# A change to a kernel

A Trainium2 kernel in Tile. Each change is traced through the code before it is run; then its result is given, and at the end why.

## The inputs

From the reference program:

~~~python
D_MODEL = 1024
BATCH = 1
SEQ = 2048
DEPTH = 1
CONV_CH = D_MODEL
CONV_K = 3
GMLP_CH = D_MODEL
GMLP_GROUPS = 8
GMLP_GROUP_CH = GMLP_CH // GMLP_GROUPS
CHUNK = 128
MEM_LEN = 256
XA_HEADS = 4
XA_HEAD_DIM = D_MODEL // XA_HEADS
XA_WIDTH = XA_HEADS * XA_HEAD_DIM
N_BRANCH = 3
W_IN_SIZES = (CONV_CH, CONV_CH, CONV_CH, GMLP_CH, GMLP_CH, XA_WIDTH, N_BRANCH * D_MODEL)
W_IN_COLS = sum(W_IN_SIZES)
W_IN_SPLITS = tuple(int(s) for s in np.cumsum(W_IN_SIZES)[:-1])
N_EXPERTS = 32
TOP_K = 4
D_FF = D_MODEL
SWIGLU_LIMIT = 7.0
SWIGLU_ALPHA = 1.702
LN_EPS = 1e-5
DEEPNORM_ALPHA = (2 * DEPTH) ** 0.25
DEEPNORM_BETA = (8 * DEPTH) ** -0.25
kernel_name = "hybrid_conv_gmlp_xattn_moe_deepnorm"
_first_inputs = setup_inputs
_narrow_inputs = setup_inputs
~~~

The reference program's inputs, by name, type and shape:

~~~text
x: float32 [1, 2048, 1024]
mem: float32 [1, 256, 1024]
w_in: float32 [1, 1024, 9216]
b_gate: float32 [1, 3072]
conv_w: float32 [1, 3, 1024]
gmlp_ws: float32 [1, 8, 128, 128]
gmlp_b: float32 [1, 8, 128]
gmlp_ln_g: float32 [1, 1024]
gmlp_ln_b: float32 [1, 1024]
mem_ln_g: float32 [1, 1024]
mem_ln_b: float32 [1, 1024]
w_kv: float32 [1, 1024, 2048]
w_conv_proj: float32 [1, 1024, 1024]
w_gmlp_proj: float32 [1, 1024, 1024]
w_xa_proj: float32 [1, 1024, 1024]
w_out: float32 [1, 1024, 1024]
ln1_g: float32 [1, 1024]
ln1_b: float32 [1, 1024]
w_router: float32 [1, 1024, 32]
b_router: float32 [1, 32]
w_gate_up: float32 [1, 32, 1024, 2048]
b_gate_up: float32 [1, 32, 2048]
w_down: float32 [1, 32, 1024, 1024]
b_down: float32 [1, 32, 1024]
ln2_g: float32 [1, 1024]
ln2_b: float32 [1, 1024]
~~~

## The kernel

This version passes the check below. Parts that the changes do not touch are left out, as marked.

~~~python
from contextlib import ExitStack
import concourse.bass as bass
import concourse.tile as tile
from concourse import mybir
from concourse.bass import ds
from concourse.masks import make_identity
from concourse._compat import with_exitstack
F32 = mybir.dt.float32
F32R = mybir.dt.float32r
BF16 = mybir.dt.bfloat16
I32 = mybir.dt.int32
U32 = mybir.dt.uint32
# ... lines 13 to 15 left out
PSUM = bass.MemoryType.PSUM
P = 128
D = 1024
KT = D // P
SEQ = 2048
TC = 512
NCHUNK = SEQ // TC
# ... lines 23 to 28 left out
UC = 256
NU = D // UC
# ... lines 31 to 33 left out
DUMMY = P
NROW = SEQ + DUMMY
LW = 32
LU = SEQ // P + 1
LSH = 12
NBLK = SEQ * TOPK // P + NE
CAPS = (552, 532, 476, 460, 416, 372, 344, 332, 324, 308, 304, 300, 288, 284, 272, 260,
        216, 212, 208, 196, 188, 188, 184, 176, 176, 160, 112, 104, 96, 80, 64, 52)
HALF = NE // 2
ORDER = tuple(r for i in range(HALF) for r in (NE - 1 - i, i))
COL_CB, COL_CC, COL_CH, COL_GU, COL_GV, COL_Q, COL_G = (i * D for i in range(7))
class Kern:
    def __init__(self, ctx, tc, a, out, dbg=None):
        self.ctx, self.tc, self.nc, self.a, self.out, self.dbg = ctx, tc, tc.nc, a, out, dbg or {}
        self.items = []
        self.bg = []
        self.scat = None
    def split(self, hi, lo, src):
# ... lines 52 to 58 stand in the diff
            self.nc.sync.dma_start(raw, src.rearrange("(k p) c -> p k c", p=P))
        return raw
    def half_unit(self):
        i, self.nhalf = self.nhalf, (self.nhalf + 1) % self.whalves
        wp, tag, bufs = (self.wp, "", 3) if i < 3 else (self.wp2, "2", self.whalves - 3)
        hi = wp.tile([P, KT // 2, UC], F32R, tag="whi" + tag, name="whi", bufs=bufs)
        lo = wp.tile([P, KT // 2, UC], F32R, tag="wlo" + tag, name="wlo", bufs=bufs)
        return hi, lo
    def split_half(self, raw, q):
        hi, lo = self.half_unit()
        self.split(hi, lo, raw[:, q * 4 : q * 4 + 4, :])
        return hi, lo
    def item(self, src, pe, epi=None, split=None):
        self.items.append((src, pe, epi, split or self.split_half))
    def run_items(self):
        items, self.items = self.items, []
        n = len(items)
        raws, parts = {}, {}
        wi = [i for i in range(n) if items[i][0] is not None]
        nl = ns = 0
        def load(upto):
            nonlocal nl
            while nl < min(upto, len(wi)):
                raws[wi[nl]] = self.load_unit(items[wi[nl]][0])
                nl += 1
# ... lines 84 to 102 stand in the diff
                self.bg.pop(0)()
            if items[i][2] is not None:
                items[i][2](ps)
    def mm_ch(self, parts, xh, xl, n, name="mm"):
        ps = self.pp.tile([P, 2, 512], F32, tag="mm", name=name)
        te = self.nc.tensor
        for q in range(2):
            hi, lo = parts[q]
            for ct in range(2):
                cs = slice(ct * P, ct * P + P)
                for k in range(4):
# ... lines 114 to 117 left out
                    te.matmul(o, hi[:, k, cs], xh[:, kk, :], start=first, stop=False)
                    te.matmul(o, hi[:, k, cs], xl[:, kk, :], start=False, stop=False)
                    te.matmul(o, lo[:, k, cs], xh[:, kk, :], start=False, stop=last)
        return ps
    def mm_tok(self, parts, xh, xl, name="mt"):
        ps = self.pp.tile([P, TT, UC], F32, tag="mm", name=name)
        te = self.nc.tensor
        for q in range(2):
            hi, lo = parts[q]
            for t in range(TT):
                tsl = slice(t * P, t * P + P)
# ... lines 129 to 137 left out
    def rstd(self, pool, v, n, name):
        ve = self.nc.vector
        hv = pool.tile([P, n], F32, tag=f"hv{n}", name="hv_" + name, bufs=2)
        ve.tensor_scalar(hv, v, EPS, None, ALU.add)
# ... lines 142 to 144 left out
        ve.tensor_scalar(y.bitcast(I32), s.bitcast(I32), -1.0, float(0x5F3759DF), ALU.mult, ALU.add)
        ve.tensor_scalar(hv, hv, -0.5, None, ALU.mult)
        for _ in range(3):
            ve.tensor_tensor(s, y, y, ALU.mult)
            ve.tensor_tensor(s, s, hv, ALU.mult)
            ve.scalar_tensor_tensor(y, s, 1.5, y, ALU.add, ALU.mult)
        return y
    def ln_stats(self, pool, x, mv, name):
        ve = self.nc.vector
# ... lines 154 to 157 left out
    def ln_affine(self, x, mean, rs, g, b):
        ve = self.nc.vector
        ve.scalar_tensor_tensor(x, x, mean, g, ALU.subtract, ALU.mult)
        ve.scalar_tensor_tensor(x, x, rs, b, ALU.mult, ALU.add)
# ... lines 162 to 165 left out
        self.bgate = cp.tile([P, 3 * KT], F32, name="bgate")
        self.convw = cp.tile([P, 3, KT], F32, name="convw")
        self.gam = cp.tile([P, KT], F32, name="gam")
        self.bet = cp.tile([P, KT], F32, name="bet")
        for j in range(3):
            nc.gpsimd.dma_start(self.convw[:, j, :], a["conv_w"][0, j].rearrange("(k p) -> p k", p=P), allow_slow_non_contiguous=True)
        nc.gpsimd.dma_start(self.bgate, a["b_gate"][0].rearrange("(k p) -> p k", p=P), allow_slow_non_contiguous=True)
        nc.gpsimd.dma_start(self.gam, a["gmlp_ln_g"][0].rearrange("(k p) -> p k", p=P), allow_slow_non_contiguous=True)
        nc.gpsimd.dma_start(self.bet, a["gmlp_ln_b"][0].rearrange("(k p) -> p k", p=P), allow_slow_non_contiguous=True)
# ... lines 175 to 181 stand in the diff
        self.ident = self.cp.tile([P, P], F32, name="ident")
# ... lines 183 to 188 stand in the diff
            self.pp = c2.enter_context(tc.tile_pool(name="pp", bufs=3, space=PSUM))
            self.pt = c2.enter_context(tc.tile_pool(name="pt", bufs=2, space=PSUM))
            self.wst = pa.tile([P, 2, KT, P], F32R, name="wst")
            self.b2 = pa.tile([P, KT, P], F32, name="b2")
            self.halo = pa.tile([P, KT, 2], F32, name="halo")
            self.bst = pa.tile([3 * NE, D], F32R, name="bst")
            self.gtt = pa.tile([3 * NE, TC], F32R, name="gtt")
            self.wr = pa.tile([P, KT, 2, NE], F32R, name="wr")
            self.brt = pa.tile([P, NE], F32, name="brt")
# ... lines 198 to 207 left out
            while self.bg:
                self.bg.pop(0)()
        with ExitStack() as c3:
            self.moe(c3)
# ... lines 212 to 217 left out
    def tr_psum(self, name):
        return self.pt.tile([P, 512], F32, tag="tr", name=name)
    def load_x(self, c):
        self.xm = self.pa.tile([P, TT, D], F32, tag="big", name="xm")
        for t in range(TT):
            row = c * TC + t * P
            self.nc.gpsimd.dma_start(self.xm[:, t, :], self.a["x"][0, row : row + P, :])
    def x_transpose(self, k):
        pt = self.tr_psum("xT")
        for t in range(TT):
            self.nc.tensor.transpose(pt[:, t * P : t * P + P], self.xm[:, t, k * P : k * P + P], self.ident)
        self.split(self.xh[:, k, :], self.xl[:, k, :], pt)
    def setup_tasks(self):
        nc, a, pa = self.nc, self.a, self.pa
        te, ve, se, gp = nc.tensor, nc.vector, nc.scalar, nc.gpsimd
        S = {}
        def load_mem():
            S["m"] = pa.tile([P, TT, D], F32, tag="Bh", name="mr")
            gp.dma_start(S["m"][:, 0:2, :], a["mem"][0].rearrange("(t p) d -> p t d", p=P))
# ... lines 237 to 244 left out
        def mem_tr():
            mt = pa.tile([P, 2, KT, MEM], F32R, tag="M", name="memT")
            self.mth, self.mtl = mt[:, 0], mt[:, 1]
            for k in range(0, KT, 2):
                pt = self.tr_psum("mT")
                for j in range(2):
                    for t in range(2):
                        te.transpose(pt[:, j * MEM + t * P : j * MEM + t * P + P], S["m"][:, t, (k + j) * P : (k + j) * P + P], self.ident)
                self.split(self.mth[:, k : k + 2, :], self.mtl[:, k : k + 2, :], pt.rearrange("p (j m) -> p j m", j=2))
# ... lines 254 to 256 left out
        def load_ws():
            S["w"] = pa.tile([P, KT, P], F32, tag="t4", name="wsr", bufs=2)
            gp.dma_start(S["w"], a["gmlp_ws"][0].rearrange("g t s -> t g s"))
            gp.affine_select(S["w"], S["w"], [[0, KT], [-1, P]], ALU.is_ge, 0.0, base=0, channel_multiplier=1)
            wrt = S["wr"] = pa.tile([P, KT, NE], F32, tag="u", name="wrt", bufs=1)
            gp.dma_start(wrt, a["w_router"][0].rearrange("(k p) e -> p k e", p=P))
            self.bcast_row(self.brt, a["b_router"][0])
        def ws_tr():
            self.split(self.wr[:, :, 0, :], self.wr[:, :, 1, :], S["wr"])
            S["f"] = pa.tile([P, KT, P], F32, tag="t4", name="wsf", bufs=2)
            for g in range(0, KT, 4):
                pt = self.tr_psum("wsT")
                for j in range(4):
                    te.transpose(pt[:, j * P : j * P + P], S["w"][:, g + j, :], self.ident)
                se.activation(S["f"][:, g : g + 4, :], pt.rearrange("p (g t) -> p g t", g=4), AF.Copy)
            self.split(self.wst[:, 0], self.wst[:, 1], S["f"])
            S["gb"] = pa.tile([P, KT, P], F32, tag="acc", name="gb")
            gp.dma_start(S["gb"], a["gmlp_b"][0].rearrange("g t -> (g t)").partition_broadcast(P))
        def ws_sum():
            ones = pa.tile([P, P], F32, tag="u", name="ones", bufs=1)
            ve.memset(ones, 1.0)
            for g in range(0, KT, 4):
                pr = self.tr_psum("rs")
                te.matmul(pr, ones, S["f"][:, g : g + 4, :].rearrange("p g t -> p (g t)"), start=True, stop=True)
                for j in range(4):
                    ve.scalar_tensor_tensor(self.b2[:, g + j, :], pr[:, j * P : j * P + P], self.bet[:, g + j : g + j + 1], S["gb"][:, g + j, :], ALU.mult, ALU.add)
        def load_bias():
            bd = S["bd"] = pa.tile([3 * NE, D], F32, tag="t4", name="bd", bufs=2)
            for i in range(3):
                gp.dma_start(bd[i * NE : i * NE + NE, :], a["b_down"][0])
        def bias():
            bd = S["bd"]
            se.activation(self.bst, bd, AF.Copy)
            mid = slice(NE, 2 * NE)
            bl = pa.tile([3 * NE, D], F32, tag="t4", name="bl", bufs=2)
# ... lines 292 to 294 left out
    def setup_items(self):
        nc, a, pa = self.nc, self.a, self.pa
        te, se = nc.tensor, nc.scalar
# ... lines 298 to 302 left out
        for which in range(2):
            for j in range(NU):
                c0 = which * D + j * UC
                self.item(a["w_kv"][0][:, c0 : c0 + UC], lambda w: self.mm_ch(w, self.mth, self.mtl, MEM), kv_epi(which, j))
        wq = {}
        def q_tr(h):
            def pe(raws):
                raw = raws[0]
                t = wq[h] = pa.tile([P, 2, 2, D], F32R, tag=("big", "M")[h % 2], name="wqT")
                for d in range(2):
                    for c4 in range(2):
                        pt = self.tr_psum("wqT")
                        for j in range(4):
                            te.transpose(pt[:, j * P : j * P + P], raw[:, c4 * 4 + j, d * P : d * P + P], self.ident)
                        cs = slice(c4 * 512, c4 * 512 + 512)
                        self.split(t[:, 0, d, cs], t[:, 1, d, cs], pt)
# ... lines 319 to 321 left out
        def q_mm(h):
            t = wq.pop(h)
            for c4 in range(2):
                stage = pa.tile([P, 4, HD], F32, tag="t4", name="mstage", bufs=2)
                for c2 in range(2):
                    ps = self.pp.tile([P, 2, 512], F32, tag="mm", name="mq")
                    for j in range(2):
                        c = c4 * 4 + c2 * 2 + j
                        o = ps[:, j, :HD]
                        cs = slice(c * P, c * P + P)
                        for d in range(2):
                            kk = 2 * h + d
                            te.matmul(o, t[:, 0, d, cs], self.kth[:, kk, :], start=d == 0, stop=False)
                            te.matmul(o, t[:, 0, d, cs], self.ktl[:, kk, :], start=False, stop=False)
                            te.matmul(o, t[:, 1, d, cs], self.kth[:, kk, :], start=False, stop=d == 1)
                    se.activation(stage[:, c2 * 2 : c2 * 2 + 2, :], ps[:, :, :HD], AF.Copy, scale=HD ** -0.5)
                nc.gpsimd.dma_start(self.md[c4 * 512 : c4 * 512 + 512, h * HD : h * HD + HD].rearrange("(k p) c -> p k c", p=P), stage)
        for h in range(HEADS):
            self.item(a["w_in"][0][:, COL_Q + h * HD : COL_Q + h * HD + HD], q_tr(h), None, split=lambda raw, q: raw)
        def v_pe(j):
            def pe(parts):
                for h2 in range(2):
                    stage = pa.tile([P, 4, UC], F32, tag="t4", name="vstage", bufs=2)
                    hi, lo = parts[h2]
                    for hh in range(2):
                        h = 2 * h2 + hh
                        ps = self.pp.tile([P, 2, 512], F32, tag="mm", name="mvv")
                        for mt in range(2):
                            o = ps[:, mt, :UC]
                            ms = slice(mt * P, mt * P + P)
# ... lines 352 to 357 left out
                        se.activation(stage[:, 2 * hh : 2 * hh + 2, :], ps[:, :, :UC], AF.Copy)
                    nc.gpsimd.dma_start(self.vd[h2 * 512 : h2 * 512 + 512, j * UC : j * UC + UC].rearrange("(k p) c -> p k c", p=P), stage)
# ... lines 360 to 362 left out
        for j in range(NU):
            self.item(a["w_xa_proj"][0][:, j * UC : j * UC + UC], v_pe(j))
    def routing_init(self):
        nc, tc, cp = self.nc, self.tc, self.cp
        gp, ve = nc.gpsimd, nc.vector
        self.lists = tc.dram_tile([NE * P * LW, 2], I32, name="lists")
        pa = self.pa
        lt = pa.tile([P, NE // 2, LU, 2], I32, tag="t4", name="lt", bufs=2)
        gp.memset(lt, 0.0)
        gp.iota(lt[:, :, :, 0], [[0, NE // 2], [0, LU]], base=SEQ, channel_multiplier=1)
        lv = self.lists.rearrange("(e p t) w -> p e (t w)", e=NE, p=P)
        for h in range(2):
            gp.dma_start(lv[:, h * NE // 2 : (h + 1) * NE // 2, : 2 * LU], lt.rearrange("p e t w -> p e (t w)"))
# ... lines 376 to 382 stand in the diff
        self.ones_b = cp.tile([P, P], BF16, name="ones_b")
        ve.memset(self.ones_b, 1.0)
        gp.affine_select(self.lower, self.ones_b, [[1, P]], ALU.is_gt, 0.0, base=0, channel_multiplier=-1)
        self.pad = cp.tile([P, 1], F32, name="pad")
        self.cum = cp.tile([P, NE], F32, name="cum")
        ve.memset(self.cum, 0.0)
    def router(self, t, th, tl):
        nc = self.nc
        te, ve = nc.tensor, nc.vector
# ... lines 392 to 401 left out
        ve.tensor_tensor(lg, ps[:, :NE], self.brt, ALU.add)
        ve.tensor_tensor(lg, ps[:, NE : 2 * NE], lg, ALU.add)
# ... lines 404 to 406 left out
        ve = self.nc.vector
# ... lines 408 to 411 left out
    def route_tasks(self, c, ts):
        nc, sm = self.nc, self.sm
        te, ve, se, gp = nc.tensor, nc.vector, nc.scalar, nc.gpsimd
        n, t0 = len(ts), ts[0]
        sl = slice(t0, t0 + n)
        S = {}
        def choose():
            gt = S["gt"] = sm.tile([P, n, TOPK], F32, tag="gt", name="gt")
            ve.tensor_tensor(gt, self.v8[:, sl, :TOPK], self.v8[:, sl, 0:1].to_broadcast([P, n, TOPK]), ALU.subtract)
            se.activation(gt, gt, AF.Exp)
# ... lines 422 to 431 left out
            ve.tensor_reduce(sel, eq.rearrange("p t k e -> p t e k"), AX.X, ALU.add)
            ve.tensor_copy(selb, sel.rearrange("p t e -> p (t e)"))
            for t in range(n):
                ve.tensor_copy(cumb[:, t * NE : t * NE + NE], self.cum)
                ve.tensor_tensor(self.cum, self.cum, sel[:, t, :], ALU.add)
        def place():
            eq, gt = S["eq"], S["gt"]
            ps = self.tr_psum("pos")
# ... lines 440 to 447 left out
            ve.tensor_reduce(pf, pq, AX.X, ALU.add)
# ... lines 449 to 455 left out
            ve.tensor_reduce(sg, gt, AX.X, ALU.add)
# ... lines 457 to 459 left out
            gp.iota(ent[:, :, :, 0], [[P, n], [0, TOPK]], base=c * TC + t0 * P, channel_multiplier=1)
            for t in range(n):
                for k in range(TOPK):
                    gp.memset(self.pad, 0.0)
                    i = gp.indirect_dma_start(
                        out=self.lists[:], out_offset=bass.IndirectOffsetOnAxis(ap=dst[:, t, k : k + 1], axis=0),
                        in_=ent[:, t, k, :], in_offset=None)
                    if self.scat is not None:
# ... lines 468 to 475 left out
            ve.tensor_reduce(g, pq.rearrange("p t k e -> p t e k"), AX.X, ALU.add)
            se.activation(gs[:, :, 0, :].bitcast(F32R), g, AF.Copy)
            ve.tensor_copy(gs[:, :, 1, :], gs[:, :, 0, :])
            ve.tensor_tensor(gs[:, :, 2, :], g, gs[:, :, 0, :], ALU.subtract)
        def spread():
            gs = S["gs"]
            pt = self.tr_psum("gT")
            for t in range(n):
                te.transpose(pt[: 3 * NE, t * P : t * P + P], gs[:, t].rearrange("p h e -> p (h e)"), self.ident)
            se.activation(self.gtt[:, t0 * P : (t0 + n) * P], pt[: 3 * NE, : n * P], AF.Copy)
        return [choose, place, spread]
    def yacc_init(self, c, t, r):
        nc = self.nc
        for q in range(2):
            ps = self.tr_psum("gb")
            nc.tensor.matmul(ps, self.gtt[:, t * P : t * P + P], self.bst[:, q * 512 : q * 512 + 512], start=True, stop=True)
# ... lines 492 to 498 stand in the diff
        cp = self.cp
        cb = sm.tile([P, NE], BF16, tag="cb", name="cb")
        ve.tensor_copy(cb, self.cum)
        ps = self.tr_psum("cnt")
        te.matmul(ps[:, :NE], self.ones_b, cb, start=True, stop=True)
        cnt = cp.tile([P, NE], F32, name="cnt")
        ve.tensor_copy(cnt, ps[:, :NE])
        key = cp.tile([P, NE], F32, name="key")
        ve.tensor_scalar(key, cnt, float(NE), None, ALU.mult)
# ... lines 508 to 511 left out
        ve.tensor_reduce(col[:, 0:1], tmp, AX.X, ALU.add)
        ve.tensor_tensor(tmp, cnt[:NE, :], self.ident[:NE, :NE], ALU.mult)
        ve.tensor_reduce(col[:, 1:2], tmp, AX.X, ALU.add)
        ve.tensor_scalar(tmp, key[:NE, :], col[:, 0:1], None, ALU.is_gt)
        ve.tensor_reduce(col[:, 2:3], tmp, AX.X, ALU.add)
        onehot = cp.tile([NE, NE], F32, name="onehot")
        ve.tensor_scalar(onehot, self.iota_e[:NE, :], col[:, 2:3], None, ALU.is_equal)
        lhs = cp.tile([NE, NE], F32, name="rlhs")
        ve.memset(lhs, 0.0)
        gp.iota(lhs[:, 0:1], [[0, 1]], base=0, channel_multiplier=1, allow_small_or_imprecise_dtypes=True)
        self.iota_c = lhs[:, 0:1]
        pe = self.tr_psum("eid")
        te.matmul(pe[:NE, :NE], lhs, onehot, start=True, stop=True)
        self.eid = cp.tile([1, NE], I32, name="eid")
# ... lines 526 to 540 stand in the diff
            if i == 0:
                e.fetch()
                for t in range(e.T):
# ... lines 544 to 560 stand in the diff
        caps = cp.tile([NE, NE], F32, name="caps")
        for r in range(NE):
            gp.memset(caps[:, r : r + 1], float(CAPS[r]))
        v = cp.tile([NE, 8], F32, name="ov")
        vi = cp.tile([NE, 2], I32, name="ovi")
        vb = cp.tile([NE, 2], BF16, name="ovb")
        cap, over, base, top, off = (v[:, i : i + 1] for i in range(5))
        ve.tensor_tensor(caps, caps, self.onehot, ALU.mult)
        ve.tensor_reduce(cap, caps, AX.X, ALU.add)
        ve.tensor_tensor(over, self.rcol[:, 1:2], cap, ALU.subtract)
        ve.tensor_scalar(over, over, 0.0, float(P - 1), ALU.max, ALU.add)
# ... lines 572 to 579 left out
        ve.tensor_tensor(top, base, over, ALU.add)
        ve.tensor_scalar(off, base, float(-P), None, ALU.mult)
        ve.tensor_tensor(off, off, cap, ALU.add)
        blk = cp.tile([NE, NBLK], F32, name="blk")
        gp.iota(blk, [[1, NBLK]], base=0, channel_multiplier=0, allow_small_or_imprecise_dtypes=True)
# ... lines 585 to 588 left out
        ve.tensor_scalar(mk[:, 1, :], blk, float(P), off, ALU.mult, ALU.add)
# ... lines 590 to 593 left out
        pt = self.tr_psum("ovt")
        te.matmul(pt[:, : 3 * NBLK], ones, mk.rearrange("e a b -> e (a b)"), start=True, stop=True)
        self.tabs = cp.tile([P, NBLK], F32, name="tabs")
        self.tabe = cp.tile([P, NBLK], I32, name="tabe")
        ve.tensor_copy(self.tabs, pt[:, NBLK : 2 * NBLK])
        ve.tensor_copy(self.tabe, pt[:, 2 * NBLK : 3 * NBLK])
        tot = cp.tile([1, 2], F32, name="tot")
        toti = cp.tile([1, 1], I32, name="toti")
        ve.tensor_reduce(tot[:, 0:1], pt[0:1, :NBLK], AX.X, ALU.add)
        ve.tensor_copy(toti, tot[:, 0:1])
        self.iota_p = cp.tile([P, 1], F32, name="iota_p")
# ... lines 605 to 632 stand in the diff
                e.gate_epi(ps, j)
            elif kind == "u":
                e.up_epi(ps, j)
            else:
                e.down_epi(ps, j)
        self.item((e, kind, j), pe, epi)
    def final(self, c4):
        nc, a = self.nc, self.a
        ve, se, gp = nc.vector, nc.scalar, nc.gpsimd
        pf = c4.enter_context(self.tc.tile_pool(name="pf", bufs=1))
        g = pf.tile([P, D], F32, name="ln2g")
        b = pf.tile([P, D], F32, name="ln2b")
        self.bcast_row(g, a["ln2_g"][0])
        self.bcast_row(b, a["ln2_b"][0])
# ... lines 647 to 653 stand in the diff
            rs = self.rstd(pf, mv[:, :, 1], G, "2")
            nm = pf.tile([P, G], F32, tag="nm", name="nm", bufs=2)
            ve.scalar_tensor_tensor(nm, mv[:, :, 0], -1.0, rs, ALU.mult, ALU.mult)
            for t in range(G):
                se.activation(y[:, t, :], y[:, t, :], AF.Identity, bias=nm[:, t : t + 1], scale=rs[:, t : t + 1])
                ve.tensor_tensor(y[:, t, :], y[:, t, :], g, ALU.mult)
                gp.tensor_tensor(y[:, t, :], y[:, t, :], b, ALU.add)
                row = (t0 + t) * P
                nc.scalar.dma_start(self.out[0, row : row + P, :], y[:, t, :])
class Chunk:
    def __init__(self, k, c):
        self.k, self.c = k, c
    def wcol(self, base, j):
        return self.k.a["w_in"][0][:, base + j * UC : base + j * UC + UC]
# ... lines 668 to 671 left out
    def emit(self, nxt):
        k, c = self.k, self.c
        a = k.a
        last = nxt is None
        if c == 0:
            early, late = k.setup_tasks()
            k.bg += early
# ... lines 679 to 681 left out
        for j in range(1, NU):
            for w in ("cc", "ch", "cb"):
                self.conv_item(w, j)
        if c == 0:
            k.item(None, lambda w: k.bg.extend(late))
            k.setup_items()
        for j in range(NU):
            k.item(self.wcol(COL_GV, j), self.zt, self.gv_epi(j))
        self.projections(0, a["w_conv_proj"][0], "y", range(NU))
        for j in range(NU):
# ... lines 692 to 694 left out
        self.projections(1, a["w_gmlp_proj"][0], "gm", range(NU))
        self.projections(2, k.vd, "pr", range(NU - 2))
        self.gate_item(2, NU - 2)
        self.gate_item(2, NU - 1)
        if not last:
            self.proj_item(2, k.vd, "pr", NU - 2, lambda: nxt.transposes(range(0, KT // 2)))
            self.proj_item(2, k.vd, "pr", NU - 1, lambda: nxt.transposes(range(KT // 2, KT)))
            nxt.conv_item("cc", 0)
            nxt.conv_item("ch", 0)
            for j in range(NU):
                k.item(a["w_out"][0][:, j * UC : j * UC + UC], lambda w: k.mm_tok(w, *self.mg), self.out_epi(j))
        else:
            self.wo = [None] * NU
            self.proj_item(2, k.vd, "pr", NU - 2)
            self.wo_item(0)
            self.wo_item(1)
            self.proj_item(2, k.vd, "pr", NU - 1)
# ... lines 712 to 723 left out
    def ch_epi(self, j):
        k, pa, ve, se = self.k, self.k.pa, self.k.nc.vector, self.k.nc.scalar
        def epi(ps):
            self.acc = pa.tile([P, 2, TC], F32, tag="acc", name="acc")
            for ct in range(2):
# ... lines 729 to 734 left out
                se.activation(acc, u[:, 2:], AF.Copy, scale=k.convw[:, 2, kk : kk + 1])
                ve.scalar_tensor_tensor(acc, u[:, 1 : TC + 1], k.convw[:, 1, kk : kk + 1], acc, ALU.mult, ALU.add)
                ve.scalar_tensor_tensor(acc, u[:, 0:TC], k.convw[:, 0, kk : kk + 1], acc, ALU.mult, ALU.add)
        return epi
    def cb_epi(self, j):
        k, ve = self.k, self.k.nc.vector
# ... lines 741 to 749 left out
    def gv_epi(self, j):
        k = self.k
        def epi(ps):
            if j == 0:
                self.gv = k.pa.tile([P, TT, D], F32, tag="big", name="gv")
            k.nc.scalar.activation(self.gv[:, :, j * UC : j * UC + UC], ps, AF.Gelu_apprx_tanh)
            if j == NU - 1:
                k.bg += [lambda t=t: self.gv_ln(t) for t in range(TT)]
        return epi
    def gv_ln(self, t):
        k, ve = self.k, self.k.nc.vector
# ... lines 761 to 768 left out
    def gate_item(self, b, j):
        self.k.item(self.wcol(COL_G + b * D, j), self.zx, self.gate_epi(b, j))
    def proj_item(self, b, w, src, j, extra=None):
# ... lines 772 to 777 left out
        k.item(w[:, j * UC : j * UC + UC], pe, self.proj_epi(b, j))
# ... lines 779 to 795 left out
    def proj_epi(self, b, j):
        k, ve = self.k, self.k.nc.vector
        def epi(ps):
# ... lines 799 to 803 left out
            for ct in range(2):
# ... lines 805 to 809 left out
                else:
                    ve.tensor_tensor(g, ps[:, ct, :], g, ALU.mult)
                    ve.tensor_tensor(m, m, g, ALU.add)
                if b == 2:
                    k.split(self.mg[0][:, kk, :], self.mg[1][:, kk, :], m)
            if b == 2 and j == NU - 1:
                self.r = k.pa.tile([P, TT, D], F32, tag="M", name="r")
                k.nc.gpsimd.dma_start(self.r, k.a["x"][0, self.c * TC : self.c * TC + TC].rearrange("(t p) d -> p t d", p=P))
                self.lw = k.pa.tile([P, 2, D], F32, tag="big", name="lw")
# ... lines 819 to 821 left out
    def gu_pe(self, j):
        k, te = self.k, self.k.nc.tensor
        def pe(w):
            ps = self.zx(w)
            fs = []
            for ct in range(2):
                g = 2 * j + ct
                f = k.tr_psum("f")
                gs = slice((g % 4) * P, (g % 4) * P + P)
# ... lines 831 to 836 left out
                fs.append(f)
            return ps, fs
        return pe
    def gu_epi(self, j):
        k, ve, se = self.k, self.k.nc.vector, self.k.nc.scalar
        def epi(r):
# ... lines 843 to 846 left out
            se.activation(gs, ps, AF.Gelu_apprx_tanh)
            for ct in range(2):
                kk = 2 * j + ct
                t = k.pa.tile([P, TT, P], F32, tag="u", name="ft", bufs=1)
                ve.scalar_tensor_tensor(
                    t, fs[ct].rearrange("p (n t) -> p n t", n=TT), k.gam[:, kk : kk + 1],
                    k.b2[:, kk : kk + 1, :].to_broadcast([P, TT, P]), ALU.mult, ALU.add)
# ... lines 854 to 857 left out
    def sc_epi(self, h):
        k, ve, se = self.k, self.k.nc.vector, self.k.nc.scalar
        def epi(ps):
            if h == 0:
                self.p = k.pa.tile([P, TT, D], F32, tag="big", name="probs")
# ... lines 863 to 865 left out
            for t in range(TT):
                se.activation(self.p[:, t, h * HD : h * HD + HD], ps[:, t, :], AF.Exp, bias=nm[:, t : t + 1], accum_out=sm[:, t : t + 1])
# ... lines 868 to 871 left out
            k.bg.append(lambda: self.p_tr(h))
        return epi
    def p_tr(self, h):
# ... lines 875 to 877 left out
        for mt in range(2):
            kk = 2 * h + mt
            pt = k.tr_psum("pT")
            for t in range(TT):
                k.nc.tensor.transpose(pt[:, t * P : t * P + P], self.p[:, t, kk * P : kk * P + P], k.ident)
            k.split(self.pr[0][:, kk, :], self.pr[1][:, kk, :], pt)
# ... lines 884 to 889 left out
    def out_epi(self, j):
        k, ve = self.k, self.k.nc.vector
        def epi(ps):
            r = self.r[:, :, j * UC : j * UC + UC]
            ve.scalar_tensor_tensor(r, r, ALPHA, ps, ALU.mult, ALU.add)
            if j == NU - 1:
# ... lines 896 to 900 left out
                for t in range(TT + 1):
                    k.bg.append(lambda t=t: norm(t))
                    if t < TT:
                        k.bg.append(lambda t=t: self.x1_tr(t))
                k.bg += k.route_tasks(self.c, range(TT))
                for h in range(2):
                    k.bg.append(lambda h=h: [k.yacc_init(self.c, t, self.r) for t in (2 * h, 2 * h + 1)])
        return epi
    def wo_item(self, j):
        k = self.k
        def split(raw, q):
# ... lines 912 to 918 left out
            else:
                self.x1s = k.slot("B")
                hi, lo = (p[:, : KT // 2, UC:] for p in self.x1s)
            k.split(hi, lo, raw[:, q * 4 : q * 4 + 4, :])
            self.wo[j] = self.wo[j] or []
            self.wo[j].append((hi, lo))
            return hi, lo
        k.item(k.a["w_out"][0][:, j * UC : j * UC + UC], lambda w: None, None, split=split)
    def last_pe(self, t):
        k, te = self.k, self.k.nc.tensor
        def pe(_):
            ps = k.pp.tile([P, NU, UC], F32, tag="mm", name="lo")
            xh, xl = self.mg
            tsl = slice(t * P, t * P + P)
            for q in range(2):
                for j in range(NU):
# ... lines 935 to 950 left out
    def last_epi(self, t):
        k, ve = self.k, self.k.nc.vector
        def epi(ps):
            r = self.r[:, t, :]
            ve.scalar_tensor_tensor(r, r, ALPHA, ps.rearrange("p j c -> p (j c)"), ALU.mult, ALU.add)
# ... lines 956 to 971 left out
    def ln1(self, t):
# ... lines 973 to 978 left out
        row = self.c * TC + t * P
        k.nc.gpsimd.dma_start(k.x1d[row : row + P, :], x)
    def x1_tr(self, t):
# ... lines 982 to 984 left out
            if not last:
                self.x1s = k.slot("B")
            self.x1t = {}
        x = self.r[:, t, :]
        i = t % 2 if last else t
        h, l = self.x1t[t] = tuple(p[:, :, i * P : i * P + P] for p in self.x1s)
        for kk in range(0, KT, 4):
            pt = k.tr_psum("x1T")
            for j in range(4):
# ... lines 994 to 1000 stand in the diff
        self.T = -(-C // P)
        self.m = C - (self.T - 1) * P
        self.half = self.m <= P // 2
        self.F = (self.T - 1) * P if self.half else C
        self.mw = self.m if self.T == 1 else max(self.m, 97)
        self.FW = self.F if self.half else (self.T - 1) * P + self.mw
        self.two = C < 256
# ... lines 1008 to 1013 stand in the diff
        self.biases()
        self.lst = k.sm.tile([P, SEQ // P, 2], I32, tag="lst", name="lst", bufs=3)
        src = k.lists.rearrange("(e p t) w -> e p (t w)", e=NE, p=P)[ds(self.reg, 1), :, : 2 * (LU - 1)]
        nc.sync.dma_start(self.lst.rearrange("p t w -> p (t w)"), src.rearrange("a p x -> (a p) x"))
    def biases(self):
# ... lines 1019 to 1025 stand in the diff
        k, nc = self.k, self.k.nc
        ve = nc.vector
        self.reg = nc.sync.value_load(k.tabe[0:1, ds(i, 1)], min_val=0, max_val=NE - 1)
        self.biases()
        dst = k.sm.tile([P, 1], I32, tag="odst", name="odst")
        pi = k.sm.tile([P, 1], I32, tag="opi", name="opi")
        ph = k.sm.tile([P, 1], I32, tag="oph", name="oph")
        st = k.sm.tile([P, 1], F32, tag="ost", name="ost")
        ve.tensor_copy(st, k.tabs[:, ds(i, 1)])
        ve.tensor_copy(dst, k.tabe[:, ds(i, 1)])
        ve.tensor_tensor(st, st, k.iota_p, ALU.add)
# ... lines 1037 to 1039 left out
        self.lst = k.sm.tile([P, 1, 2], I32, tag="olst", name="olst")
        nc.gpsimd.indirect_dma_start(
            out=self.lst[:, 0, :], out_offset=None, in_=k.lists[:],
            in_offset=bass.IndirectOffsetOnAxis(ap=dst[:], axis=0))
    def src(self, kind, j):
        a = self.k.a
        if kind == "d":
            w = a["w_down"][0][ds(self.reg, 1), :, j * UC : j * UC + UC]
        else:
            c0 = (kind == "u") * D + j * UC
            w = a["w_gate_up"][0][ds(self.reg, 1), :, c0 : c0 + UC]
# ... lines 1051 to 1053 left out
    def gather(self, t):
        k, nc = self.k, self.k.nc
        m = self.rows(t)
        xg = self.xg[t] = k.px.tile([P, D], F32, tag="xg", name="xg", bufs=2)
        nc.gpsimd.indirect_dma_start(
            out=xg[:m, :], out_offset=None, in_=k.x1d[:],
            in_offset=bass.IndirectOffsetOnAxis(ap=self.lst[:m, t, 0:1], axis=0))
    def prep(self, t):
        k, nc = self.k, self.k.nc
        m = self.rows(t)
        xg = self.xg.pop(t)
        for h in range(0, KT, 4):
            pt = k.tr_psum("xsT").rearrange("p (j t) -> p j t", j=4)
            for j in range(4):
                nc.tensor.transpose(pt[:, j, :m], xg[:m, (h + j) * P : (h + j) * P + P], k.ident[:m, :m])
            cs = slice(t * P, t * P + m)
            k.split(self.xs[:, h : h + 4, 0, cs], self.xs[:, h : h + 4, 1, cs], pt[:, :, :m])
    def up(self, parts, kind, j):
        k, te = self.k, self.k.nc.tensor
        C, xs = self.C, self.xs
        pss = [k.pp.tile([P, 2, 512], F32, tag="mm", name="up") for _ in self.sub]
        for q in range(2):
            hi, lo = parts[q]
            for (s0, s1), ps in zip(self.sub, pss):
                for ct in range(2):
                    cs = slice(ct * P, ct * P + P)
                    for kk in range(4):
                        kg = q * 4 + kk
                        first, last = kg == 0, kg == KT - 1
                        if self.two:
                            o = ps[:, ct, : 2 * C]
                            xv = xs[:, kg, :, :].rearrange("p h c -> p (h c)")
                            te.matmul(o, hi[:, kk, cs], xv, start=first, stop=False)
                            te.matmul(ps[:, ct, :C], lo[:, kk, cs], xs[:, kg, 0, :], start=False, stop=last)
                        else:
                            o = ps[:, ct, : s1 - s0]
                            te.matmul(o, hi[:, kk, cs], xs[:, kg, 0, s0:s1], start=first, stop=False)
                            te.matmul(o, hi[:, kk, cs], xs[:, kg, 1, s0:s1], start=False, stop=False)
                            te.matmul(o, lo[:, kk, cs], xs[:, kg, 0, s0:s1], start=False, stop=last)
        return pss
    def biased(self, t, ps, ct, b, hi_lim, lo_lim, n):
        ve, se = self.k.nc.vector, self.k.nc.scalar
        C = self.C
        if self.two:
            se.activation(t, ps[:, ct, C : 2 * C], AF.Identity, bias=b)
            ve.tensor_tensor(t, ps[:, ct, :C], t, ALU.add)
            if lo_lim is None:
# ... lines 1101 to 1103 left out
        else:
            ve.tensor_scalar(t, ps[:, ct, :n], b, hi_lim, ALU.add, ALU.min)
    def gate_epi(self, pss, j):
        k, se = self.k, self.k.nc.scalar
        X2 = k.px.tile([P, 2, self.C], F32, tag="X", name="X")
        self.X = []
        for (s0, s1), ps in zip(self.sub, pss):
            n = s1 - s0
            X = X2[:, :, s0:s1]
            for ct in range(2):
                b = self.bgu[:, 2 * j + ct : 2 * j + ct + 1]
                self.biased(X[:, ct, :n], ps, ct, b, LIMIT, None, n)
            se.activation(X[:, :, :n], X[:, :, :n], AF.Gelu_apprx_sigmoid)
            self.X.append(X)
    def up_epi(self, pss, j):
        k, ve = self.k, self.k.nc.vector
        if j == 0:
            n = KT * 2 * self.FW
            flat = k.px.tile([P, n + self.half * KT * P], F32R, tag="act" + self.cls, name="act")
# ... lines 1123 to 1129 left out
        for (s0, s1), ps, X in zip(self.sub, pss, self.X):
            n = s1 - s0
            for ct in range(2):
                kk = 2 * j + ct
                b = self.bgu[:, KT + kk : KT + kk + 1]
                t = k.px.tile([P, 512], F32, tag="ut", name="ut", bufs=2)
# ... lines 1136 to 1147 left out
    def down(self, parts, j):
        k, te = self.k, self.k.nc.tensor
        T = self.T
        pss = [k.pp.tile([P, 4, UC], F32, tag="mm", name="dn") for _ in range(-(-T // 4))]
        for q in range(2):
            hi, lo = parts[q]
            for t in range(T):
                ps = pss[t // 4]
                half = self.half and t == T - 1
                m = self.mw if t == T - 1 else P
                for kk in range(4):
                    kg = q * 4 + kk
                    first = kg == 0 and t % 2 == 0
                    last = kg == KT - 1 and (t % 2 == 1 or t == T - 1)
# ... lines 1162 to 1165 left out
                        te.matmul(o, av, lo[:, kk, :], start=False, stop=last)
                    else:
                        o = ps[:m, t % 4, :]
                        ah, al = (self.act[:, kg, h, t * P : t * P + m] for h in range(2))
                        te.matmul(o, ah, hi[:, kk, :], start=first, stop=False)
                        te.matmul(o, ah, lo[:, kk, :], start=False, stop=False)
                        te.matmul(o, al, hi[:, kk, :], start=False, stop=last)
        return pss
    def down_epi(self, pss, j):
# ... lines 1175 to 1183 stand in the diff
            g = self.lst[:m, t, 1:2].bitcast(F32)
            y = self.yr[:m, t, cs]
            if self.half and t == T - 1:
                lo = k.px.tile([P // 2, UC], F32, tag="ut", name="dlo", bufs=2)
                ve.tensor_copy(lo[:m, :], ps[P // 2 : P // 2 + m, t % 4, :])
                ve.tensor_tensor(lo[:m, :], ps[:m, t % 4, :], lo[:m, :], ALU.add)
# ... lines 1190 to 1200 stand in the diff
    k = Kern(ctx, tc, a, out, dbg)
    with tc.manual_schedule():
        k.phase_a()
_INS = [
    "x", "mem", "w_in", "b_gate", "conv_w", "gmlp_ws", "gmlp_b", "gmlp_ln_g", "gmlp_ln_b", "mem_ln_g", "mem_ln_b",
    "w_kv", "w_conv_proj", "w_gmlp_proj", "w_xa_proj", "w_out", "ln1_g", "ln1_b", "w_router", "b_router",
    "w_gate_up", "b_gate_up", "w_down", "b_down", "ln2_g", "ln2_b",
]
def kernel(**inputs):
# ... lines 1210 to 1214 left out
    for name in _INS:
        arr = _np.ascontiguousarray(inputs[name])
        arrays[f"in_{name}"] = arr
        args[name] = nc.dram_tensor(f"in_{name}", arr.shape, mybir.dt.from_np(arr.dtype), kind="ExternalInput").ap()
    out = nc.dram_tensor("out", (1, SEQ, D), F32, kind="ExternalOutput").ap()
# ... lines 1220 to 1223 left out
~~~

## The check

Each version is built for the chip and then run in the instruction-level simulator with its race detector on. The run must end, and the outputs must be finite and agree with the reference within bounds. A version can fail by a data race, a semaphore race, a deadlock, NaN or inf, wrong values, a read of memory that it has not written, or a refusal by the build. The simulator fills memory that was never written with NaN and refuses most reads of bytes that still belong to an earlier tile. Tile gives a tile its slot at its first write; tiles of one tag take their slots in the order in which the code first writes them, while other ready work may be reordered; a deadlock over slots is found when the kernel is built. The race detector takes semaphore waits and drains, with what follows from them, as order. Queue order serves between TensorE's matmuls and transposes, except in the row-tile case below; on another engine it does not order a compute instruction's write after an earlier compute instruction's read, whatever the distance. It also counts as data races, when nothing orders them, two engines on one PSUM bank and 32-partition quadrant, reads included; two matmuls from different row tiles of one tiling mode into one bank and quadrant; and two Pool instructions in which different Q7 cores both read or both write the same 16 partitions, the cores being counted from each operand's start partition. A wait on an engine's compute instruction covers its earlier compute instructions. Most reads of SBUF or PSUM bytes last written under another tensor's name are refused, padding included.

## Change 1, to the kernel above

~~~diff
--- before.py
+++ after.py
@@ -52,7 +52,9 @@
         self.nc.scalar.activation(hi, src, AF.Copy)
         self.nc.vector.tensor_tensor(lo, src, hi.bitcast(F32), ALU.subtract)
     def load_unit(self, src):
-        raw = self.wp.tile([P, KT, UC], F32, tag="raw", name="raw", bufs=2)
+        i, self.nraw = self.nraw, (self.nraw + 1) % self.wraws
+        wp, tag, bufs = (self.wp, "", 2) if i < 2 else (self.wp2, "2", self.wraws - 2)
+        raw = wp.tile([P, KT, UC], F32, tag="raw" + tag, name="raw", bufs=bufs)
         if isinstance(src, tuple):
             self.nc.sync.dma_start(raw, src[0].src(*src[1:]))
         else:
@@ -84,19 +86,20 @@
         def split(upto):
             nonlocal ns
             while ns < min(upto, 2 * len(wi)):
+                load(ns // 2 + self.wraws)
                 i = wi[ns // 2]
                 parts.setdefault(i, []).append(items[i][3](raws[i], ns % 2))
                 if ns % 2:
                     raws.pop(i)
                 ns += 1
-        load(2)
+        load(self.wraws)
         split(2)
         done = 0
         for i in range(n):
             if items[i][0] is not None:
                 done += 1
                 split(2 * done + self.whalves - 3)
-                load(ns // 2 + 2)
+                load(ns // 2 + self.wraws)
                 split(2 * done + max(2, self.whalves - 2))
             ps = items[i][1](parts.pop(i, None))
             if self.bg:
@@ -175,7 +178,7 @@
     def phase_a(self):
         nc, tc, a = self.nc, self.tc, self.a
         self.x1d = tc.dram_tile([NROW, D], F32, name="x1d")
-        self.yacc = tc.dram_tile([NROW, D], F32, name="yacc")
+        self.yacc = [tc.dram_tile([NROW, D // 2], F32, name=f"yacc{h}") for h in range(2)]
         self.md = tc.dram_tile([D, D], F32, name="md")
         self.vd = tc.dram_tile([D, D], F32, name="vd")
         self.cp = self.ctx.enter_context(tc.tile_pool(name="const", bufs=1))
@@ -183,6 +186,7 @@
         make_identity(nc, self.ident)
         self.wp = self.ctx.enter_context(tc.tile_pool(name="wp", bufs=1))
         self.whalves, self.nhalf = 3, 0
+        self.wraws, self.nraw = 2, 0
         with ExitStack() as c2:
             self.pa = pa = c2.enter_context(tc.tile_pool(name="pa", bufs=1))
             self.sm = c2.enter_context(tc.tile_pool(name="sm", bufs=1))
@@ -376,7 +380,8 @@
         z = pa.tile([P, D], F32, tag="acc", name="z")
         gp.memset(z, 0.0)
         gp.dma_start(self.x1d[SEQ:NROW, :], z)
-        gp.dma_start(self.yacc[SEQ:NROW, :], z)
+        for h in range(2):
+            gp.dma_start(self.yacc[h][SEQ:NROW, :], z[:, : D // 2])
         self.iota_e = cp.tile([P, NE], F32, name="iota_e")
         gp.iota(self.iota_e, [[1, NE]], base=0, channel_multiplier=0, allow_small_or_imprecise_dtypes=True)
         self.lower = cp.tile([P, P], BF16, name="lower")
@@ -492,7 +497,8 @@
             x = r[:, t, q * 512 : q * 512 + 512]
             nc.vector.scalar_tensor_tensor(x, x, ALPHA, ps, ALU.mult, ALU.add)
         row = c * TC + t * P
-        nc.gpsimd.dma_start(self.yacc[row : row + P, :], r[:, t, :])
+        for h in range(2):
+            nc.gpsimd.dma_start(self.yacc[h][row : row + P, :], r[:, t, h * 512 : h * 512 + 512])
     def rank(self):
         nc, sm = self.nc, self.sm
         te, ve, se, gp = nc.tensor, nc.vector, nc.scalar, nc.gpsimd
@@ -526,15 +532,18 @@
         ve.tensor_copy(self.eid, pe[0:1, :NE])
         self.rcol, self.onehot = col, onehot
     def moe(self, c3):
-        nc, tc, a = self.nc, self.tc, self.a
-        te, ve, se, gp = nc.tensor, nc.vector, nc.scalar, nc.gpsimd
+        tc = self.tc
         self.sm = c3.enter_context(tc.tile_pool(name="sm2", bufs=1))
+        self.pp = c3.enter_context(tc.tile_pool(name="pp2", bufs=3, space=PSUM))
+        self.pt = c3.enter_context(tc.tile_pool(name="pt2", bufs=2, space=PSUM))
         self.px = c3.enter_context(tc.tile_pool(name="px", bufs=1))
         self.wp2 = c3.enter_context(tc.tile_pool(name="wp2", bufs=1))
-        self.whalves, self.nhalf = 5, 0
-        self.pp = c3.enter_context(tc.tile_pool(name="pp2", bufs=3, space=PSUM))
-        self.pt = c3.enter_context(tc.tile_pool(name="pt2", bufs=2, space=PSUM))
-        exps = [Expert(self, i, r) for i, r in enumerate(ORDER)]
+        self.whalves, self.nhalf = 6, 0
+        self.wraws, self.nraw = 3, 0
+        self.experts()
+        self.overflow()
+    def experts(self):
+        exps = [Expert(self, r) for r in ORDER]
         for i, e in enumerate(exps):
             prev = exps[i - 1] if i else None
             nxt = exps[i + 1] if i + 1 < len(exps) else None
@@ -544,17 +553,15 @@
                     e.gather(t)
                 for t in range(e.T):
                     e.prep(t)
-            for j in range(NU):
-                self.eitem(e, "g", j, nxt)
-                self.eitem(e, "u", j, nxt)
-                if prev is not None:
-                    self.eitem(prev, "d", j, nxt)
+            steps = [(x, kind, j) for j in range(NU) for x, kind in ((e, "g"), (e, "u"), (prev, "d")) if x is not None]
+            todo = nxt.schedule(len(steps)) if nxt is not None else {}
+            for n, (x, kind, j) in enumerate(steps):
+                self.eitem(x, kind, j, todo.get(n, ()))
         for j in range(NU):
-            self.eitem(exps[-1], "d", j, None)
+            self.eitem(exps[-1], "d", j)
         self.run_items()
         while self.bg:
             self.bg.pop(0)()
-        self.overflow()
     def overflow(self):
         nc, tc, cp = self.nc, self.tc, self.sm
         te, ve, se, gp = nc.tensor, nc.vector, nc.scalar, nc.gpsimd
@@ -605,28 +612,26 @@
         gp.iota(self.iota_p, [[0, 1]], base=0, channel_multiplier=1, allow_small_or_imprecise_dtypes=True)
         n = nc.values_load(toti[0:1, 0:1], min_val=0, max_val=NBLK)
         with tc.For_i(0, n, 1) as i:
-            e = Expert(self, 1, None)
+            e = Expert(self, None)
             e.xs = self.px.tile([P, KT, 2, P], F32R, tag="xsb", name="xs")
             e.xg = {}
             e.fetch_block(i)
             e.gather(0)
             e.prep(0)
             for j in range(NU):
-                self.eitem(e, "g", j, None)
-                self.eitem(e, "u", j, None)
+                self.eitem(e, "g", j)
+                self.eitem(e, "u", j)
             for j in range(NU):
-                self.eitem(e, "d", j, None)
+                self.eitem(e, "d", j)
             self.run_items()
-    def eitem(self, e, kind, j, nxt):
+    def eitem(self, e, kind, j, todo=()):
         def pe(w):
-            if kind == "g" and nxt is not None:
-                if j == 0:
-                    nxt.fetch()
-                else:
-                    n = -(-nxt.T // 3)
-                    for t in range((j - 1) * n, min(j * n, nxt.T)):
-                        nxt.gather(t)
-                        self.bg.append(lambda t=t: nxt.prep(t))
+            for after, f in todo:
+                if not after:
+                    f()
+            late = [f for after, f in todo if after]
+            if late:
+                self.bg.append(lambda: [f() for f in late])
             return e.down(w, j) if kind == "d" else e.up(w, kind, j)
         def epi(ps):
             if kind == "g":
@@ -647,7 +652,8 @@
         G = 2
         for t0 in range(0, SEQ // P, G):
             y = pf.tile([P, G, D], F32, tag="y", name="y", bufs=4)
-            nc.sync.dma_start(y, self.yacc[t0 * P : (t0 + G) * P, :].rearrange("(t p) d -> p t d", p=P))
+            for h in range(2):
+                nc.sync.dma_start(y[:, :, h * 512 : h * 512 + 512], self.yacc[h][t0 * P : (t0 + G) * P, :].rearrange("(t p) d -> p t d", p=P))
             mv = pf.tile([P, G, 2], F32, tag="mv", name="mv", bufs=2)
             for t in range(G):
                 self.ln_stats(pf, y[:, t, :], mv[:, t, :], "2")
@@ -994,7 +1000,7 @@
                 k.nc.tensor.transpose(pt[:, j * P : j * P + P], x[:, (kk + j) * P : (kk + j) * P + P], k.ident)
             k.split(h[:, kk : kk + 4, :], l[:, kk : kk + 4, :], pt.rearrange("p (j t) -> p j t", j=4))
 class Expert:
-    def __init__(self, k, pos, r):
+    def __init__(self, k, r):
         self.k, self.r = k, r
         self.cls = "a" if r is not None and r < HALF else "b"
         C = self.C = P if r is None else CAPS[r]
@@ -1008,6 +1014,15 @@
         n = 1 if C <= 512 else 2
         h = -(-C // n // 4) * 4
         self.sub = [(i * h, min(C, i * h + h)) for i in range(n)]
+    def schedule(self, n):
+        todo = {i: [] for i in range(n)}
+        todo[0].append((False, self.fetch))
+        for t in range(self.T):
+            g = min(1 + 2 * t, n - 4 + t // 2)
+            p = min(4 + 2 * t, n - 1)
+            todo[g].append((False, lambda t=t: self.gather(t)))
+            todo[p].append((True, lambda t=t: self.prep(t)))
+        return todo
     def fetch(self):
         k, nc, a = self.k, self.k.nc, self.k.a
         self.reg = nc.sync.value_load(k.eid[0:1, self.r : self.r + 1], min_val=0, max_val=NE - 1)
@@ -1019,7 +1034,7 @@
         k, nc, a = self.k, self.k.nc, self.k.a
         self.bgu = k.sm.tile([P, 2 * KT], F32, tag="bgu", name="bgu", bufs=3)
         nc.sync.dma_start(self.bgu, a["b_gate_up"][0][ds(self.reg, 1), :].rearrange("a (k p) -> p (a k)", p=P), allow_slow_non_contiguous=True)
-        nc.vector.tensor_scalar(self.bgu[:, KT:], self.bgu[:, KT:], 1.0, None, ALU.add)
+        nc.gpsimd.tensor_scalar(self.bgu[:, KT:], self.bgu[:, KT:], 1.0, None, ALU.add)
         self.xs = k.px.tile([P, KT, 2, self.C], F32R, tag="xs" + self.cls, name="xs")
         self.xg = {}
     def fetch_block(self, i):
@@ -1175,9 +1190,9 @@
         k, nc = self.k, self.k.nc
         ve, se, gp = nc.vector, nc.scalar, nc.gpsimd
         T = self.T
-        if j == 0:
-            self.yr = k.px.tile([P, T, D], F32, tag="yr" + self.cls, name="yr")
-        cs = slice(j * UC, j * UC + UC)
+        if j % 2 == 0:
+            self.yr = k.px.tile([P, T, D // 2], F32, tag="yr" + self.cls, name="yr")
+        cs = slice(j % 2 * UC, j % 2 * UC + UC)
         for t in range(T):
             ps = pss[t // 4]
             m = self.rows(t)
@@ -1190,11 +1205,11 @@
                 se.activation(y, lo[:m, :], AF.Copy, scale=g)
             else:
                 se.activation(y, ps[:m, t % 4, :], AF.Copy, scale=g)
-        if j == NU - 1:
+        if j % 2:
             for t in range(T):
                 m = self.rows(t)
                 gp.indirect_dma_start(
-                    out=k.yacc[:], out_offset=bass.IndirectOffsetOnAxis(ap=self.lst[:m, t, 0:1], axis=0),
+                    out=k.yacc[j // 2][:], out_offset=bass.IndirectOffsetOnAxis(ap=self.lst[:m, t, 0:1], axis=0),
                     in_=self.yr[:m, t, :], in_offset=None, compute_op=ALU.add)
 @with_exitstack
 def tile_kernel(ctx: ExitStack, tc: tile.TileContext, a, out, dbg=None):
~~~

### Trace

1. The hunks in the diff's order.
 - `load_unit`: rotates between `wp` tag "raw" (2 buffers) and `wp2` tag "raw2" (`wraws - 2` buffers), counted by `nraw`.
 - `run_items`: `load(ns // 2 + self.wraws)` before every split; the constants 2 become `wraws`.
 - `yacc`: one [2176, 1024] DRAM tile becomes two of [2176, 512]; the zero rows, `yacc_init`, the scatter and `final` follow.
 - `phase_a`: `wraws, nraw = 2, 0`.
 - `moe`: PSUM pools opened earlier, `whalves` 5 to 6, `wraws` 3, body moved to `experts`.
 - `eitem` takes a `todo` list; `schedule` places fetch, gathers and preps.
 - `biases`: the +1.0 on `bgu` moves from VectorE to GpSimd.
 - `down_epi`: `yr` holds 512 columns, a new tile at j = 0 and 2; scatters at j = 1 and 3.

2. Does phase A change order? There `wraws` = 2 and `whalves` = 3. At trip d, ns = 2d on entry, `split(2d)` does nothing, and `load(d + 2)` loads index d+1. The new load inside `split(2d + 2)` asks for d+2 at ns = 2d and again at 2d+1, which is already met. At the start, `load(2)` precedes `split(2)`, whose inner load also asks for 2. The trace is the same, including the Q items whose split returns the raw tile itself. Slot choice has i in {0, 1}, so `wp2` is never touched before it exists.

3. Can a third raw tile or a sixth half be overwritten early in the MoE? `load(3)` fills raw 0, raw 1, raw2 0; `split(2)` makes halves 0 and 1 of item 0.
 Trip 1: `split(5)`; at ns = 2 it loads index 3, tag "raw", in the slot of item 0, whose two splits are already written. At ns = 4 index 4 takes item 1's slot, after halves 2 and 3. `split(6)` makes half 5. Items 0 to 2 then hold six halves and there are six slots (3 + 3).
 Trip 2: half 6 takes half 0's slot, and item 0's matmuls have been emitted. In general trip d has halves up to 2d+3 when item d-1 runs, so live halves are 2d-2 to 2d+3, six. Each new first write follows the last reader of its slot. The total of 8 + 31·12 + 4 = 384 items is a multiple of 3, and 768 halves a multiple of 6, so the overflow loop starts at zero. Its body has 12 items and 24 halves. Closed.

4. Is an expert's register loaded before its weights are fetched? Loads run to index d+3 at trip d, four items past the running item. `nxt.fetch` runs in the `pe` of step 0, and the next expert's first item is 8 steps later for the first expert and 12 for the others. `lst` has 3 buffers: at step 0 of e the slot comes from expert e-2, whose last `down_epi` was emitted at step 11 of e-1. Closed.

5. The gather and prep schedule, with `xg` at 2 buffers. For n = 12, T = 5: gathers at 1, 3, 5, 7, 9; preps at 4, 6, 8, 10, 11. Gather 2 at step 5 follows prep 0 at 4; gather 3 at 7 follows prep 1 at 6; gather 4 at 9 follows prep 2 at 8. All preps are emitted before the next expert's first `up`, because `bg` is popped after `pe` in the same trip and holds one function.

6. The first expert has no `prev`, so n = 8, and `nxt` is r = 0 with T = 5. Gathers: `min(1 + 2t, 4 + t//2)` gives 1, 3, 5, 5, 6. Preps: 4, 6, 7, 7, 7. Gather 3 at step 5 finds tiles 1 and 2 live, since prep 1 is only written at step 6; gather 4 at step 6 needs prep 2 of step 7. Is that a slot deadlock?
 The gather waits on GpSimd. Prep 1 needs gather 1, TensorE, and splits on ScalarE and VectorE; nothing in steps 5 to 7 of this expert needs a later GpSimd instruction, as there are no scatters and its `bgu` add came with `fetch`. So prep 1 frees gather 3, then step 7's matmuls lead to prep 2, which frees gather 4, and preps 3 and 4 follow. First writes keep code order 0, 1, 2, 3, 4. Here these slot waits on a release written later are a wait and no cycle. The Q items of phase A are likewise loaded over before their transposes are written: at trip d index d+1 is loaded before item d-1's `pe` reads its raw. No deadlock follows.

7. Is `xs` overwritten while read? `ORDER` alternates classes b, a, b, a. The tag "xs"+cls of `nxt` was last held by `prev`, whose `up` items ended before e's steps; `prev`'s remaining "d" steps read `act`. Preps start at step 4. Closed.

8. The `bgu` add on GpSimd: SBUF operand, immediate scalar, 128 partitions from 0 in place, fp32; GpSimd lacks PSUM, which is not used here. The DMA writes before it and ACT and VectorE read after, cross-engine edges that Tile sets. Two such adds are on different tiles, and each core keeps its own partitions. Could the Pool wait on `bgu` close a cycle with sync? Sync's earlier loads wait only on splits and matmuls emitted before. No.

9. `yr`: at j = 2 the new tile takes the single slot after j = 1's scatters have read it; those scatters depend only on instructions emitted earlier, so there is a stall at most. `cs` is 0:256 then 256:512, both written for rows :m before the scatter of `[:m, t, :]`, 512 wide, into a 512-wide row. `j // 2` gives 0 and 1. The Trainium skill's DMA page warns that accumulates on the same bytes need the earlier one's semaphore; the two halves are separate tensors, and on one tensor Tile orders the writes as whole-tile accesses. Padding rows are SEQ + p, distinct within one DMA.

10. `yacc` readers: dummy rows come from `z[:, :512]`, all zero; token rows from `r` after both q parts are written. `final` loads both halves of `y` before `ln_stats`. All are written under the new names.

11. PSUM: pp2 3 × 2 banks plus pt2 2 banks = 8, as before.

12. SBUF in the MoE, bytes per partition. xs: a 8·2·552·4 = 35328, b 13824. act: a (8192 + 1024)·4 = 36864; b 8·2·225·4 = 14400. X 4416, ut 4096, xg 8192. yr: 10240 + 4096. wp: 24576 + 16384 = 40960. wp2: 24576 + 8192 = 32768. Sum 205184, against 203136 before (+16384 for wp2, −14336 for yr). The limit of the Trainium skill's SBUF page is about 208 KiB, leaving about 7,600. Printed const tiles come to about 2 KiB (ident 512, two bf16 tables 512, several of 128). sm2: caps 128, blk 384, tabs and tabe 768, `mk` 1152 if fp32, lst 384, bgu 192 and small ones, about 3.5 to 4 KiB. That leaves 1 to 2 KiB. Some tiles stand in left-out lines, so the sum is close but shows no overrun.

13. Every slot reuse, name and row width traced agrees. The riskiest new access is gather 3 of the second expert in a two-slot `xg`; it closes on `todo[p].append((True, lambda t=t: self.prep(t)))`, since prep 1 needs nothing behind that gather. The remaining doubts are the build's view of that wait and the thin SBUF margin. A pass is forecast.

Verdict before the run: it passes the check (chance of passing: 77 in 100).

### Result

The version passed the check.

## Why change 1 passed

A near version read memory that it had not written, or went out of bounds:

~~~text
RuntimeError: Attempt to read data for sbuf tensor xs_20208 (id: 1698) accessed memory that's potentially conflicting with
  - lw_19249 (line 823, id: 1617)
~~~

From that version to this one:

~~~diff
--- before.py
+++ after.py
@@ -628,8 +628,9 @@
         def pe(w):
             for after, f in todo:
-                if after:
-                    self.bg.append(f)
-                else:
+                if not after:
                     f()
+            late = [f for after, f in todo if after]
+            if late:
+                self.bg.append(lambda: [f() for f in late])
             return e.down(w, j) if kind == "d" else e.up(w, kind, j)
         def epi(ps):
~~~

The tightest place is the first expert, which has no `prev`, so `schedule(8)` runs for the next one, r = 0, with T = 5. `p = min(4 + 2 * t, n - 1)` gives prep steps 4, 6, 7, 7, 7: three preps share the last step. `run_items` pops one `bg` entry per item, after its `pe`. What keeps this right is `self.bg.append(lambda: [f() for f in late])`: the three preps form one entry, popped in the trip of step 7, before the next expert's first `up` is emitted.

The near version appended each prep on its own. Step 7 then popped only prep 2. The next item's `up` was emitted before preps 3 and 4, whose columns 384:512 and 512:552 lie in the second sub-range (276, 552). This `xs` is the first of class "a", so its unwritten bytes had been phase A's. That fits the message, which names an `xs` read over `lw`; that `xs_20208` is this very tile is likely, not printed. With n = 12 and T = 5 the steps are 4, 6, 8, 10, 11, one per item, so only the short first expert breaks.

The deciding rule comes from the code (one pop per item) and from the check: no read of an earlier tile's bytes.

On a chip. No chip run of this version is shown, and a pass in the simulator leaves that open.

The trace in hindsight. The forecast was right. Step 5 decided it: "holds one function" is what the `late` lambda ensures, and it closes the near version's fault, though the hand run there was n = 12, where no two preps share a step. Step 6 wrote the critical 4, 6, 7, 7, 7 but tested it only for a slot deadlock, and step 13 picked that wait as the riskiest point. One sentence of step 8 is too narrow: sync's earlier loads do not wait "only on splits and matmuls", since `fetch` also issues the `bgu` and `lst` loads there, and those wait for the last readers of their slots, among them the Pool scatters that take `lst` as offsets; these readers too are emitted before, so its answer stands. The pass settles the two doubts left in step 13: the build accepted the gather 3 wait, and SBUF space sufficed. Step 9's "Tile orders the writes as whole-tile accesses" rested on a guess about the builder; step 12 left unprinted tiles out, as it said.

To carry over. When deferred work goes into a queue that pops one entry per item, count the entries falling on the last step for the shortest schedule as well as the usual one, and check that all run before their first reader.
